# A change to a kernel

A Trainium2 kernel in raw Bass. Each change is traced through the code before it is run; then its result is given, and at the end why.

## The inputs

From the reference program:

~~~python
D_MODEL = 2048
BATCH = 1
SEQ = 256
DEPTH = 2
N_MIXERS = 2
NORM_EPS = 1e-6
GLA_HEADS = 4
GLA_QK = D_MODEL // 2
GLA_V = D_MODEL
GLA_DK = GLA_QK // GLA_HEADS
GLA_DV = GLA_V // GLA_HEADS
GLA_GATE_RANK = 16
GLA_GATE_TAU = 16.0
GLA_CHUNK = 64
GLA_IN = 2 * GLA_QK + 2 * GLA_V + GLA_GATE_RANK
MLA_HEADS = 16
MLA_Q_RANK = 512
MLA_KV_RANK = 512
MLA_NOPE = 128
MLA_ROPE = 64
MLA_V = 128
MLA_WIDTH = MLA_HEADS * MLA_V
MLA_IN = MLA_Q_RANK + MLA_KV_RANK + MLA_ROPE + MLA_WIDTH
ROPE_THETA = 10000.0
Q_BLOCK = 128
DEPTH_2 = 1
NSA_HEADS = 8
NSA_KV_HEADS = 2
NSA_GROUP = NSA_HEADS // NSA_KV_HEADS
HEAD_DIM = 128
NSA_DIM = NSA_HEADS * HEAD_DIM
NSA_KV_DIM = NSA_KV_HEADS * HEAD_DIM
CMP_BLOCK = 32
CMP_STRIDE = 16
SEL_BLOCK = 64
SEL_TOPK = 16
WINDOW = 512
WIN_Q_BLOCK = 128
SEL_Q_BLOCK = 64
FORCE_SCORE = 1e9
DN_HEADS = 8
DN_HEAD_DIM = 128
DN_DIM = DN_HEADS * DN_HEAD_DIM
DN_CHUNK = 64
CONV_K = 4
D_FF = -(-(8 * D_MODEL) // (3 * 256)) * 256
NEG_INF = -1e30
def setup_inputs(seed=0):
    out = dict(first_inputs(seed))
    for name, value in second_inputs(seed + 1).items():
        if name != "x":
            out[name + "_2"] = value
    return out
def setup_inputs(seed=0):
    import zlib
    import numpy as np
    out = dict(_drawn_inputs(seed))
    spreads = {}
    factors = {'norm1_w_2': 8.0,
     'dn_norm_w_2': 8.0,
     'cmp_pe_k_2': 41.469,
     'cmp_w1_k_2': 2.915,
     'cmp_w2_k_2': 2.987,
     'cmp_pe_v_2': 200.0,
     'norm2_w_2': 17.622,
     'norm_f_w_2': 22.086}
    for name, (base, spread) in spreads.items():
        noise = np.random.default_rng([zlib.crc32(name.encode()), seed]).standard_normal(out[name].shape)
        drawn = base * np.exp(spread * noise) if base else spread * noise
        out[name] = __import__('jax').numpy.asarray(drawn.astype(out[name].dtype))
    for name, factor in factors.items():
        out[name] = (out[name] * factor).astype(out[name].dtype)
    return out
~~~

## The kernel

This version passes the check below. Parts that the changes do not touch are left out, as marked.

~~~python
from contextlib import ExitStack
import numpy as np
import concourse.bass as bass
from concourse import mybir
from concourse.alu_op_type import AluOpType as ALU
F32 = mybir.dt.float32
F32R = mybir.dt.float32r
I32 = mybir.dt.int32
ACT = mybir.ActivationFunctionType
AX = mybir.AxisListType.X
ds = bass.ds
P = 128
S = 256
NT = S // P
D = 2048
KD = D // P
EPS = 1e-6
# ... lines 18 to 22 left out
W = 512
HIDDEN = -1e30
GLA_H, GLA_DK, GLA_DV, GLA_RANK, GLA_TAU = 4, 256, 512, 16, 16.0
GLA_QK, GLA_V = GLA_H * GLA_DK, GLA_H * GLA_DV
MLA_H, MLA_RANK, NOPE, ROPE = 16, 512, 128, 64
MLA_SCALE = float(NOPE + ROPE) ** -0.5
LATENT = 2 * MLA_RANK + ROPE
HD = 128
NSA_H, NSA_KV, NSA_G = 8, 2, 4
# ... lines 32 to 35 left out
DN_H = 8
# ... lines 37 to 42 left out
    upto = same & (i[:, None] <= i[None, :])
    after = same & (i[:, None] > i[None, :])
# ... lines 45 to 67 left out
def program(nc, A):
    with ExitStack() as ctx:
        def sb(name, shape, dt=F32):
            return ctx.enter_context(nc.sbuf_tensor(name, shape, dt))
        def sem(name):
            return ctx.enter_context(nc.semaphore(name))
        X = sb("residual", [P, NT, D])
        with nc.sbuf_tensor("hidden_T_high", [P, KD, S], F32R) as high, \
                nc.sbuf_tensor("hidden_T_low", [P, KD, S], F32R) as low:
            HT = (high, low)
        spare = sb("spare", [P, 2 * KD * S])
# ... lines 79 to 85 left out
        proj = sb("projections", [P, 13600])
        scr = sb("scratch", [P, 9216])
        gate_stage = sb("gate_stage", [P, 2, NT, W])
        extra = sb("extra", [P, 4096])
        gates_dram = nc.dram_tensor("merge_gates", (P, 2 * D // W, NT * W), F32, kind="Internal").ap()
        ps = ctx.enter_context(nc.psum_tensor("banks", [P, 8, 512], F32))
# ... lines 92 to 99 left out
        small = {}
# ... lines 101 to 113 left out
        ident, upto, after, ones = C("ident"), C("upto"), C("after"), C("ones")
        v_step, a_step = sem("vector_step"), sem("scalar_step")
        steps = {"v": 0, "a": 0}
        def V(ins):
            steps["v"] += 1
            ins.then_inc(v_step, 1)
            nc.vector.wait_ge(v_step, steps["v"])
        def Sc(ins):
# ... lines 122 to 127 stand in the diff
        high_ready, low_ready, split_used = sem("weights_high_ready"), sem("weights_low_ready"), sem("split_weights_used")
# ... lines 129 to 133 left out
        class Product:
# ... lines 135 to 150 left out
            def over(self, eng, body, peel_last=False):
                body(0)
                end = self.rounds - (1 if peel_last else 0)
                if end > 2:
                    with eng.Fori(1, end) as i:
                        body(i)
                elif end == 2:
                    body(1)
                if peel_last and self.rounds > 1:
                    body(self.rounds - 1)
# ... lines 161 to 184 left out
            def split(self, eng, i, n, k):
# ... lines 186 to 189 left out
                if eng is nc.scalar:
# ... lines 191 to 194 left out
                    nc.scalar.copy(hi, raw).then_inc(high_ready, 1)
# ... lines 196 to 249 left out
            def tensor(self, pe):
                def body(i):
                    c = self.chunk0
                    for n, (w, kt, _, _, width, acts, turned) in enumerate(self.chunks):
                        if not (isinstance(i, int) and c + i * len(self.chunks) < 2):
                            pe.wait_ge(chunk_evicted[c % 2], i * (len(self.chunks) // 2) + c // 2)
                        b = 2 * (c % 2)
                        if self.native:
                            for k0 in range(0, kt, SLOT_K):
                                u, _ = self.place_of(n, k0)
                                pe.wait_ge(landed[u % SLOTS], 16 * (u // SLOTS + 1))
                                acts(ring[:, u % SLOTS, :, :], k0, b).then_inc(native_used, 1)
                            c += 1
                            continue
                        for k in range(kt):
                            self.multiply(pe, i, n, k, b)
                        c += 1
                self.over(pe, body)
            def wait_done(self, eng, i, n):
                if self.native:
                    eng.wait_ge(native_used, self.native0 + sum(c[1] for c in self.chunks[:n + 1]) // SLOT_K)
                else:
                    _, q = self.place_of(n, self.chunks[n][1])
                    eng.wait_ge(split_used, i * self.tiles + q)
            def wait_evicted(self, eng):
                end = self.chunk0 + len(self.chunks) * self.rounds
                eng.wait_ge(chunk_evicted[0], (end + 1) // 2)
                if end > 1:
                    eng.wait_ge(chunk_evicted[1], end // 2)
            def run(self, eng, which=(), body_of=None, after=None, side=iter(())):
                def body(i):
                    final = isinstance(i, int) and i == self.rounds - 1
                    for n, chunk in enumerate(self.chunks):
                        if not self.native:
                            for k in range(PARTS, chunk[1]):
                                self.split(eng, i, n, k)
                                next(side, None)
                            if n + 1 < len(self.chunks):
                                for k in range(PARTS):
                                    self.split(eng, i, n + 1, k)
                            elif not final:
                                for k in range(PARTS):
                                    self.split(eng, i + 1, 0, k)
                            elif after is not None:
                                after.prime(eng)
                        if n in which:
                            self.wait_done(eng, i, n)
# ... lines 297 to 308 left out
        def evict_wide(prod, dst, off, after=None, side=iter(())):
            per = len(prod.chunks)
            def body(i, n, b):
                for t in range(NT):
                    last = nc.scalar.copy(dst[:, t, piece(i, per * W, off + n * W, W)], ps[:, b + t, :])
                return last
            prod.run(nc.scalar, range(per), body, after, side)
        def evict_tail(prod, dst, off, n, after=None, side=iter(())):
# ... lines 317 to 323 left out
        squares, inverse, rooted = sem("norm_squares"), sem("norm_inverse"), sem("norm_rooted")
        scaled = [sem("norm_scaled_by_scalar"), sem("norm_scaled_by_vector")]
        chunk_squared = sem("chunk_squared")
        class Turn:
# ... lines 328 to 335 left out
            def tensor(self, pe):
                for g, (tiles, _) in enumerate(self.groups):
                    if g >= 4:
                        pe.wait_ge(copied_out[g % 2], self.out0[g % 2] + (g - 4) // 2 + 1)
                    for src, col in tiles:
                        rows, width = src.shape[0], src.shape[1]
                        last = pe.transpose(ps[0:width, 4 + g % 4, col:col + rows], src, ident[0:rows, 0:rows])
                    last.then_inc(turned, 1)
# ... lines 344 to 358 left out
            def scalar(self):
                self.copies(nc.scalar, 1)
            def wait(self, eng):
                eng.wait_ge(copied_out[0], self.out0[0] + (len(self.groups) + 1) // 2)
                if len(self.groups) > 1:
                    eng.wait_ge(copied_out[1], self.out0[1] + len(self.groups) // 2)
# ... lines 365 to 375 left out
        class Halve:
# ... lines 377 to 382 left out
            def tensor(self, pe):
                for g in range(self.n):
                    if g >= 4:
                        pe.wait_ge(low_out, self.first + g - 3)
                    for kk in range(2):
                        for t in range(NT):
                            o = kk * S + t * P
                            last = pe.transpose(ps[:, 4 + g % 4, o:o + P], self.src(t, 2 * g + kk), ident)
                    last.then_inc(turned, 1)
            def scalar(self):
                for g in range(self.n):
                    nc.scalar.wait_ge(turned, self.turned0 + g + 1)
                    for kk in range(2):
                        k = 2 * g + kk
                        x = ps[:, 4 + g % 4, kk * S:(kk + 1) * S]
                        last = nc.scalar.copy(self.dst(k)[0], x) if self.gain is None else \
                            nc.scalar.activation(self.dst(k)[0], x, ACT.Copy, scale=self.gain(k))
                    last.then_inc(high_out, 1)
# ... lines 401 to 411 left out
            def wait(self, eng):
                eng.wait_ge(low_out, self.first + self.n)
        class Norm:
# ... lines 415 to 419 left out
            def scalar(self, ready=None):
                if self.sums is None:
                    for t in range(NT):
                        if ready is not None:
                            nc.scalar.wait_ge(*ready(t))
                        Sc(nc.scalar.activation(self.junk, self.src(t), ACT.Square, accum_out=self.rstd[:, t:t + 1]))
                nc.scalar.sem_inc(squares, 1)
                nc.scalar.wait_ge(inverse, self.nth)
                Sc(nc.scalar.activation(self.rstd, self.rstd, ACT.Sqrt))
                nc.scalar.sem_inc(rooted, 1)
                if self.dst is not None:
                    Sc(nc.scalar.activation(self.dst(0), self.src(0), ACT.Copy, scale=self.rstd[:, 0:1]))
                nc.scalar.sem_inc(scaled[0], 1)
            def vector(self):
                nc.vector.wait_ge(squares, self.nth)
# ... lines 435 to 443 left out
            def wait(self, eng):
                for n in range(NT):
                    eng.wait_ge(scaled[n], self.nth)
        def view(buf, off, *dims):
            n = int(np.prod(dims))
            v = buf[:, off:off + n]
            if len(dims) == 2:
                return v.rearrange("p (a b) -> p a b", a=dims[0])
            if len(dims) == 3:
                return v.rearrange("p (a b c) -> p a b c", a=dims[0], b=dims[1])
            if len(dims) == 4:
                return v.rearrange("p (a b c d) -> p a b c d", a=dims[0], b=dims[1], c=dims[2])
            return v
        def junk_q():
            return extra[:, 2304:2304 + MLA_RANK]
        class Attention:
# ... lines 460 to 523 left out
            def scalar(self, fill=nothing):
                for h in range(self.h):
# ... lines 526 to 539 left out
                    nc.scalar.copy(self.pt[:, h % 2, :], ps[:, 6, 0:3 * P]).then_inc(self.copied, 1)
# ... lines 541 to 548 left out
        g_proj = view(proj, 0, NT, 6160)
        G_K, G_V, G_G, G_LOW = GLA_QK, 2 * GLA_QK, 2 * GLA_QK + GLA_V, 2 * GLA_QK + 2 * GLA_V
# ... lines 551 to 557 left out
        sums = view(stat, 24, NT, D // W)
        def square_chunk(t, j, src):
            Sc(nc.scalar.activation(ps[:, 4, :], src, ACT.Square, accum_out=sums[:, t, j:j + 1]))
        def x_norm(name, gain, sums=None):
# ... lines 562 to 571 left out
        la = view(scr, 0, NT, GLA_QK)
        tmp_a = view(scr, 2048, NT, GLA_QK)
# ... lines 574 to 580 left out
        g_o = view(proj, 0, NT, 6160)[:, :, 0:D]
# ... lines 582 to 584 left out
        gst_r = stat[:, 8:16]
# ... lines 586 to 590 left out
        gk_exp, gk_dec = sem("gla_gate_exp"), sem("gla_decay_ready")
        gk_abs = sem("gla_gate_abs")
        cum_done, cum_exp, cum_free = sem("gla_cumulated"), sem("gla_cumulated_exp"), sem("gla_cumulated_used")
        groups = []
# ... lines 595 to 607 left out
        go_done, go_out = sem("gla_output_done"), sem("gla_output_evicted")
        gs_done, gs_out = sem("gla_update_done"), sem("gla_state_ready")
        gate_act = sem("gla_gate_activated")
        gn_sq, gn_inv, gn_rs, gn_out = sem("gla_norm_squares"), sem("gla_norm_inverse"), sem("gla_norm_ready"), sem("gla_gated")
        turn_go = Halve(lambda t, k: g_o[:, t, k * P:(k + 1) * P], KD, hidden)
        prod_gla_out = wide(A["w_gla_out"], KD, 4, 0, hidden)
        def gla_tensor(pe):
            prod_gla_low.wait_evicted(pe)
            turn_low.tensor(pe)
            turn_low.wait(pe)
            for t in range(NT):
                for n in range(2):
# ... lines 620 to 627 stand in the diff
            last.then_inc(cum_done, 1)
            pe.wait_ge(cum_free, 2)
            for k in range(8):
                for t in range(NT):
                    last = pe.matmul(ps[:, 0, k * NCH + 2 * t:k * NCH + 2 * t + 2], la[:, t, k * P:(k + 1) * P],
# ... lines 633 to 637 left out
            turn_qk.wait(pe)
# ... lines 639 to 641 left out
            for t in range(NT):
                for par in range(2):
# ... lines 644 to 655 left out
                    if par == 0:
                        for h in range(GLA_H):
# ... lines 658 to 669 left out
                            if t == 1:
                                pe.wait_ge(go_out, h + 1)
# ... lines 672 to 681 left out
                            last.then_inc(go_done, 1)
# ... lines 683 to 692 stand in the diff
                for n in range(2):
                    e = tmp_a[:, t, n * W:(n + 1) * W]
# ... lines 695 to 701 stand in the diff
            turn_qk.scalar()
            for t in range(NT):
                Sc(act.activation(g_proj[:, t, G_G:G_G + GLA_V], g_proj[:, t, G_G:G_G + GLA_V], ACT.Silu))
            act.sem_inc(gate_act, 1)
# ... lines 706 to 721 stand in the diff
            prod_gla_low.wait_evicted(v)
# ... lines 723 to 726 left out
            for t in range(NT):
# ... lines 728 to 743 stand in the diff
                    V(v.scalar_tensor_tensor(out=q, in0=q, scalar=float(GLA_DK) ** -0.5, in1=ps[:, 2 * t + n, :],
                                             op0=ALU.mult, op1=ALU.mult))
                    V(v.tensor_tensor(keT_tmp[:, 0:W], k, ps[:, 4 + 2 * t + n, :], ALU.mult))
                    V(v.tensor_tensor(k, k, tmp_a[:, t, c], ALU.mult))
# ... lines 748 to 754 left out
            for t in range(NT):
                for par in range(2):
# ... lines 757 to 770 left out
                    if par == 0:
                        for h in range(GLA_H):
                            a = t * GLA_H + h
# ... lines 774 to 794 stand in the diff
        M_G = LATENT
# ... lines 796 to 804 stand in the diff
        m_krT = extra[:, 2048:2048 + S]
        m_kT = view(proj, 6272, MLA_H, S)
        m_buf = proj[:, 10368:13600]
# ... lines 808 to 817 left out
        prod_q = Product([(A["w_qb"], 4, n * W, 0, W, hidden, False) for n in range(6)])
        prod_kv = wide(A["w_kvb"], 4, 8, 0, lambda k: hidden(4 + k))
        q_turned = turn_tokens("mla_q", lambda t, k: m_q[:, t, k * 192:k * 192 + NOPE], MLA_H, m_qT)
# ... lines 821 to 824 left out
        angles, tables, rotated, m_gate = (sem("mla_" + n) for n in ("angles", "tables", "rotated", "gate_activated"))
# ... lines 826 to 839 left out
        prod_mla_out = wide(A["w_mla_out"], KD, 4, 0, hidden)
# ... lines 841 to 874 left out
        def mla_rotate():
            v = nc.vector
            v.wait_ge(tables, 1)
            prod_q.wait_evicted(v)
            H2 = ROPE // 2
            for t in range(NT):
                q = m_q[:, t, :].rearrange("p (h d) -> p h d", h=MLA_H)
                out = m_qr[:, t, :].rearrange("p (h d) -> p h d", h=MLA_H)
# ... lines 883 to 893 stand in the diff
        O_DN = O_G + 3 * NSA_H
        O_Z = O_DN + 3 * DN_H * HD
        O_AB = O_Z + DN_H * HD
        O_M = O_AB + 2 * DN_H
        z_tok = view(proj, 0, NT, DN_H * HD)
        n_g = view(proj, 2048, NT, 3 * NSA_H)
        d_ab = view(proj, 2096, NT, 2 * DN_H)
# ... lines 901 to 903 left out
        convd = raw[:, :, 0:S]
# ... lines 905 to 908 left out
        n_buf = scr[:, 6144:8464]
# ... lines 910 to 924 left out
        prod_ng = Product([(A["w_in2"], KD, O_G, 0, 3 * NSA_H, hidden, False)])
        prod_z = wide(A["w_in2"], KD, 2, O_Z, hidden)
# ... lines 927 to 945 left out
        groups = turn_tokens("nsa_unused", lambda t, k: n_qkv[:, t, k * P:(k + 1) * P], NSA_H, lambda k: n_qT[:, k, :]).groups
# ... lines 947 to 950 left out
        turn_n = Turn("nsa_qk", groups)
# ... lines 952 to 963 left out
        def nsa_finish(h, bank, inv):
            which, hh = h // NSA_H, h % NSA_H
            for t in range(NT):
                g = n_g[:, t, 3 * hh + 1 + which:3 * hh + 2 + which]
                V(nc.vector.tensor_tensor(c_fac[:, t:t + 1], inv[:, t:t + 1], g, ALU.mult))
                o = n_qkv[:, t, hh * HD:(hh + 1) * HD]
                V(nc.vector.scalar_tensor_tensor(out=o, in0=ps[:, bank, t * P:(t + 1) * P], scalar=c_fac[:, t:t + 1],
                                                 in1=o, op0=ALU.mult, op1=ALU.add))
        attend2 = Attention("nsa", 2 * NSA_H, nsa_parts, nsa_value, NSA_SCALE, n_buf, nsa_finish)
        turn_no = Halve(lambda t, k: n_qkv[:, t, k * P:(k + 1) * P], NSA_H, hidden)
# ... lines 974 to 981 stand in the diff
            pe.wait_ge(c_keys, 1)
# ... lines 983 to 987 left out
            last.then_inc(c_scored, 1)
# ... lines 989 to 994 stand in the diff
                                     c_v[:, 4 * n:4 * n + 4, :].rearrange("p h d -> p (h d)"), start=True, stop=True)
# ... lines 996 to 1000 left out
        def nsa_scalar():
# ... lines 1002 to 1011 stand in the diff
# ... lines 1012 to 1014 left out
        def nsa_rotate():
            v = nc.vector
            cos, sin = (C(n).rearrange("p (t f) -> p t f", t=NT) for n in ("cos2", "sin2"))
            prod_n.wait_evicted(v)
            H2 = HD // 2
            for t in range(NT):
                q = n_qkv[:, t, 0:NQ].rearrange("p (h d) -> p h d", h=NSA_H)
                sets = [(q, NSA_H)]
                for idx in (0, 2, 4):
                    o = NQ + 2 * idx * HD
                    sets.append((n_qkv[:, t, o:o + 2 * HD].rearrange("p (h d) -> p h d", h=2), 2))
                for x, n in sets:
                    t1, t2 = (n_tmp[:, j, 0:n * H2].rearrange("p (h d) -> p h d", h=n) for j in range(2))
                    c, s = (over(a[:, t:t + 1, :], [P, n, H2]) for a in (cos, sin))
                    rotate(x[:, :, 0:H2], x[:, :, H2:], c, s, t1, t2, x[:, :, 0:H2], x[:, :, H2:])
                    yield
            v.sem_inc(n_rot, 1)
# ... lines 1032 to 1037 stand in the diff
                pe_t = small["cmp_pe"][:, j * CMP_BLOCK:(j + 1) * CMP_BLOCK].unsqueeze(2)
                for hk in range(NSA_KV):
                    base = n_kT[:, j, hk, 0:NCMP * CMP_STRIDE].rearrange("p (c r) -> p r c", r=CMP_STRIDE)
                    next_ = n_kT[:, j, hk, CMP_STRIDE:(NCMP + 1) * CMP_STRIDE].rearrange("p (c r) -> p r c", r=CMP_STRIDE)
                    for half, src in enumerate((base, next_)):
                        r = slice(half * CMP_STRIDE, (half + 1) * CMP_STRIDE)
                        V(v.tensor_tensor(n_blk[:, j, r, hk * NCMP:(hk + 1) * NCMP], src,
# ... lines 1045 to 1050 stand in the diff
            prod_cmp.wait_evicted(v)
            V(v.tensor_tensor(c_u, c_h, c_h, ALU.mult))
            V(v.tensor_scalar(c_u, c_u, GELU_A, 1.0, ALU.mult, ALU.add))
# ... lines 1054 to 1102 left out
        def mats(n):
            return view(scr, n * NM * P, NM, P) if n < 8 else view(proj, base + (n - 8) * NM * P, NM, P)
        (d_u0, d_ct, d_er, d_dt, d_at, d_lt, d_x, d_xt, d_kg, d_kd, d_vb) = (mats(n) for n in range(11))
# ... lines 1106 to 1119 stand in the diff
            "row_inputs", "rows", "row_exps", "clamped", "decay_ready", "products", "systems_ready", "tokens"))
# ... lines 1121 to 1137 left out
            return part_of(a, hf).rearrange("p (h t) n -> p h t n", t=NT)
# ... lines 1139 to 1153 stand in the diff
                for hf in HALVES:
                    pe.wait_ge(b_rows, 2 * bt + hf + 1)
                    for m in ms(hf):
                        pe.matmul(BANK(0)[:, m, :], ones, d_u0[:, m, :], start=True, stop=True)
                        last = pe.matmul(BANK(2)[:, m, :], ones, d_ct[:, m, :], start=True, stop=True)
                    last.then_inc(b_rowed, 1)
                if bt == 0:
                    pe.wait_ge(l2_done, 1)
# ... lines 1162 to 1224 left out
                    last.then_inc(b_in, 1)
                pe.wait_ge(b_fin, bt + 1)
# ... lines 1227 to 1261 stand in the diff
                    Sc(act.activation(part_of(d_er, hf), part_of(BANK(0), hf), ACT.Exp))
                    act.sem_inc(b_erow, 1)
                for hf in HALVES:
                    act.wait_ge(b_clamped, 2 * bt + hf + 1)
                    Sc(act.activation(part_of(d_dt, hf), part_of(d_dt, hf), ACT.Exp))
# ... lines 1267 to 1290 left out
                Sc(act.activation(d_nst, d_nst, ACT.Sqrt))
                act.sem_inc(b_nrs, 1)
# ... lines 1293 to 1299 stand in the diff
            prod_dn.wait_evicted(v)
            cw = small["conv"]
            for f in range(3 * DN_H):
                if f >= 4:
                    v.wait_ge(conv_act, f - 3)
                t = conv_tmp[:, f % 4, :]
                V(v.tensor_scalar(t, raw[:, f, 0:S], cw[:, CONV_K * f:CONV_K * f + 1], None, ALU.mult))
                for j in range(1, CONV_K):
                    V(v.scalar_tensor_tensor(out=t, in0=raw[:, f, j:j + S], scalar=cw[:, CONV_K * f + j:CONV_K * f + j + 1],
                                             in1=t, op0=ALU.mult, op1=ALU.add))
                v.sem_inc(conv_done, 1)
                yield
        def conv_scalar():
            for _ in range(2):
                yield
            for f in range(3 * DN_H):
                nc.scalar.wait_ge(conv_done, f + 1)
                nc.scalar.activation(convd[:, f, :], conv_tmp[:, f % 4, :], ACT.Silu).then_inc(conv_act, 1)
# ... lines 1318 to 1343 stand in the diff
            for bt in range(DN_H // HB):
                def col(a, hf):
                    h = bt * HB + hf * H2
                    return over(a[:, :, h:h + H2].rearrange("p t h -> p h t").unsqueeze(3), wide4)
# ... lines 1348 to 1442 left out
                turn_do[bt].wait(v)
# ... lines 1444 to 1461 left out
        def merge_scalar(after):
            act = nc.scalar
            pr = prod_up
            for i in range(pr.rounds):
                for n in range(2):
# ... lines 1467 to 1470 left out
                    act.activation(gates_of(i)[n], gates_of(i)[n], ACT.Sigmoid).then_inc(gates_bounded, 1)
# ... lines 1472 to 1542 left out
        def add_residual(prod, after=None):
# ... lines 1544 to 1577 left out
        def square_residual(prod, after=None):
# ... lines 1579 to 1592 left out
        def _(sp):
# ... lines 1594 to 1603 left out
        def _(pool):
            pool.dma_start(const[:, :], A["const"]).then_inc(s_first, 16)
            pool.dma_start(small["l0_pre"][:, :], A["small"]["l0_pre"]).then_inc(s_first, 16)
# ... lines 1607 to 1630 left out
        def _(act):
# ... lines 1632 to 1647 left out
            evict_tail(prod_mla_tail, m_proj, 3072, 64, prod_q)
            prod_mla_tail.wait_evicted(act)
            norm_q.scalar()
            norm_kv.scalar()
# ... lines 1652 to 1663 stand in the diff
            act.dma_start(gain_row, A["l1_post"].to_broadcast([P, D])).then_inc(s_row[1], 16)
            square_product(prod_mla_out, 1, prod_dn)
# ... lines 1666 to 1669 left out
            def to_raw(i, n, b):
                for t in range(2):
# ... lines 1672 to 1678 stand in the diff
            evict_tail(prod_ab, d_ab, 0, 2 * DN_H, None, conv)
            for _ in conv:
                pass
# ... lines 1682 to 1695 left out
        def _(v):
# ... lines 1697 to 1709 left out
            prod_mla.run(v, after=prod_mla_tail)
            prod_mla_tail.run(v, after=prod_q)
            norm_q.vector()
            norm_kv.vector()
# ... lines 1714 to 1723 stand in the diff
            v.sem_inc(m_done, 1)
            turn_mo.vector()
            post_vector(prod_mla_out, post1, 1, prod_dn)
            norm2.vector()
            turn2.vector()
# ... lines 1729 to 1739 stand in the diff
                pass
# ... lines 1741 to 1757 left out
        def _(pe):
            pe.wait_ge(s_first, 32)
            norm0.wait(pe)
            turn0.tensor(pe)
            turn0.wait(pe)
# ... lines 1763 to 1768 left out
            turn_go.wait(pe)
            prod_gla_out.tensor(pe)
            norm1.wait(pe)
            turn1.tensor(pe)
            turn1.wait(pe)
            prod_mla.tensor(pe)
            prod_mla_tail.tensor(pe)
            norm_kv.wait(pe)
            turn_cq.tensor(pe)
            turn_cq.wait(pe)
# ... lines 1779 to 1790 stand in the diff
            attend.tensor(pe)
            pe.wait_ge(m_done, 1)
            turn_mo.tensor(pe)
            turn_mo.wait(pe)
            prod_mla_out.tensor(pe)
            norm2.wait(pe)
            turn2.tensor(pe)
            turn2.wait(pe)
# ... lines 1799 to 1801 left out
            turn_no.wait(pe)
# ... lines 1803 to 1806 left out
            turn_mix.wait(pe)
            prod_o.tensor(pe)
            norm3.wait(pe)
            turn3.tensor(pe)
            turn3.wait(pe)
# ... lines 1812 to 1814 left out
def kernel(**inputs):
# ... lines 1816 to 1822 left out
    conv = a["conv_w_2"][0, :, 0, :]
    small = {
# ... lines 1825 to 1857 left out
    A["out"] = nc.dram_tensor("out_y", (S, D), F32, kind="ExternalOutput").ap()
# ... lines 1859 to 1861 left out
~~~

## The check

Each version is built for the chip and then run in the instruction-level simulator with its race detector on. The run must end, and the outputs must be finite and agree with the reference within bounds. A version can fail by a data race, a semaphore race, a deadlock, NaN or inf, wrong values, a read of memory that it has not written, or a refusal by the build. The simulator fills memory that was never written with NaN and refuses most reads of bytes that still belong to an earlier tile.

## Change 1, to the kernel above

~~~diff
--- before.py
+++ after.py
@@ -122,6 +122,10 @@
             steps["a"] += 1
             ins.then_inc(a_step, 1)
             nc.scalar.wait_ge(a_step, steps["a"])
+        def every(n, pieces):
+            for _ in pieces:
+                for _ in range(n):
+                    yield
         def nothing():
             pass
         landed = [sem(f"weights_landed_{n}") for n in range(SLOTS)]
@@ -620,8 +624,8 @@
                     last = pe.matmul(ps[:, 2 * t + n, :], lowT[0:GLA_RANK, t * P:(t + 1) * P],
                                      gk2[:, n * W:(n + 1) * W], start=True, stop=True)
             last.then_inc(gk_done, 1)
-            pe.wait_ge(gk_dec, 1)
-            for t in range(NT):
+            for t in range(NT):
+                pe.wait_ge(gk_dec, t + 1)
                 for n in range(2):
                     pe.matmul(ps[:, 2 * t + n, :], upto, la[:, t, n * W:(n + 1) * W], start=True, stop=True)
                     last = pe.matmul(ps[:, 4 + 2 * t + n, :], after, la[:, t, n * W:(n + 1) * W], start=True, stop=True)
@@ -683,10 +687,12 @@
         def gla_scalar():
             turn_low.scalar()
             act = nc.scalar
-            act.wait_ge(gk_abs, 1)
-            Sc(act.activation(tmp_a, tmp_a, ACT.Exp, scale=-1.0))
-            Sc(act.activation(tmp_a, tmp_a, ACT.Ln, bias=1.0))
-            act.sem_inc(gk_exp, 1)
+            for t in range(NT):
+                act.wait_ge(gk_abs, t + 1)
+                Sc(act.activation(tmp_a[:, t, :], tmp_a[:, t, :], ACT.Exp, scale=-1.0))
+            for t in range(NT):
+                Sc(act.activation(tmp_a[:, t, :], tmp_a[:, t, :], ACT.Ln, bias=1.0))
+                act.sem_inc(gk_exp, 1)
             act.wait_ge(cum_done, 1)
             act.wait_ge(gk_used, 1)
             for t in range(NT):
@@ -695,7 +701,7 @@
                     Sc(act.activation(e, ps[:, 2 * t + n, :], ACT.Exp, scale=-1.0))
                     Sc(act.activation(ps[:, 2 * t + n, :], ps[:, 2 * t + n, :], ACT.Exp))
                     Sc(act.activation(ps[:, 4 + 2 * t + n, :], ps[:, 4 + 2 * t + n, :], ACT.Exp))
-            act.sem_inc(cum_exp, 1)
+                    act.sem_inc(cum_exp, 1)
             act.wait_ge(dl_done, 1)
             Sc(act.activation(dlT, ps[:, 0, 0:8 * NCH].rearrange("p (k c) -> p k c", k=8), ACT.Exp))
             act.sem_inc(dl_ready, 1)
@@ -706,16 +712,15 @@
             for t in range(NT):
                 for h in range(GLA_H):
                     act.wait_ge(go_done, t * GLA_H + h + 1)
-                    act.copy(g_o[:, t, h * GLA_DV:(h + 1) * GLA_DV], ps[:, h, :]).then_inc(go_out, 1)
-            act.wait_ge(go_out, NT * GLA_H)
-            for t in range(NT):
-                for h in range(GLA_H):
-                    Sc(act.activation(tmp_a[:, 0, 0:GLA_DV], g_o[:, t, h * GLA_DV:(h + 1) * GLA_DV], ACT.Square,
+                    Sc(act.copy(g_o[:, t, h * GLA_DV:(h + 1) * GLA_DV], ps[:, h, :]))
+                    act.sem_inc(go_out, 1)
+                    Sc(act.activation(g_junk, g_o[:, t, h * GLA_DV:(h + 1) * GLA_DV], ACT.Square,
                                       accum_out=gst_r[:, t * GLA_H + h:t * GLA_H + h + 1]))
-            act.sem_inc(gn_sq, 1)
-            act.wait_ge(gn_inv, 1)
-            Sc(act.activation(gst_r, gst_r, ACT.Sqrt))
-            act.sem_inc(gn_rs, 1)
+                act.sem_inc(gn_sq, 1)
+                act.wait_ge(gn_inv, t + 1)
+                r = gst_r[:, t * GLA_H:(t + 1) * GLA_H]
+                Sc(act.activation(r, r, ACT.Sqrt))
+                act.sem_inc(gn_rs, 1)
             turn_go.scalar()
         def gla_vector():
             v = nc.vector
@@ -728,16 +733,19 @@
                 for n in range(2):
                     V(v.tensor_tensor(la[:, t, n * W:(n + 1) * W], ps[:, 2 * t + n, :],
                                       small["gla_bias"][:, n * W:(n + 1) * W], ALU.add))
-            V(v.scalar_tensor_tensor(out=tmp_a, in0=la, scalar=-1.0, in1=la, op0=ALU.mult, op1=ALU.max))
-            v.sem_inc(gk_abs, 1)
+                V(v.scalar_tensor_tensor(out=tmp_a[:, t, :], in0=la[:, t, :], scalar=-1.0, in1=la[:, t, :],
+                                         op0=ALU.mult, op1=ALU.max))
+                v.sem_inc(gk_abs, 1)
             V(v.tensor_scalar(la, la, 0.0, 1.0 / GLA_TAU, ALU.min, ALU.mult))
-            v.wait_ge(gk_exp, 1)
-            V(v.scalar_tensor_tensor(out=la, in0=tmp_a, scalar=-1.0 / GLA_TAU, in1=la, op0=ALU.mult, op1=ALU.add))
-            v.sem_inc(gk_dec, 1)
+            for t in range(NT):
+                v.wait_ge(gk_exp, t + 1)
+                V(v.scalar_tensor_tensor(out=la[:, t, :], in0=tmp_a[:, t, :], scalar=-1.0 / GLA_TAU, in1=la[:, t, :],
+                                         op0=ALU.mult, op1=ALU.add))
+                v.sem_inc(gk_dec, 1)
             v.sem_inc(gk_used, 1)
-            v.wait_ge(cum_exp, 1)
             for t in range(NT):
                 for n in range(2):
+                    v.wait_ge(cum_exp, 2 * t + n + 1)
                     c = slice(n * W, (n + 1) * W)
                     q = g_proj[:, t, n * W:(n + 1) * W]
                     k = g_proj[:, t, G_K + n * W:G_K + (n + 1) * W]
@@ -774,21 +782,25 @@
                             v.wait_ge(ga_done, a + 1)
                             V(v.tensor_tensor(gAT[:, a % 2, :], ps[:, 4 + a % 2, 0:P], upto, ALU.mult))
                             v.sem_inc(ga_masked, 1)
-            v.wait_ge(gn_sq, 1)
-            V(v.tensor_scalar(gst_r, gst_r, 1.0 / GLA_DV, EPS, ALU.mult, ALU.add))
-            V(v.reciprocal(gst_r, gst_r))
-            v.sem_inc(gn_inv, 1)
-            v.wait_ge(gn_rs, 1)
-            v.wait_ge(gate_act, 1)
-            for t in range(NT):
+                        v.wait_ge(gate_act, 1)
+                        gate = g_proj[:, t, G_G:G_G + GLA_V].rearrange("p (h d) -> p h d", h=GLA_H)
+                        V(v.tensor_tensor(gate, gate, over(small["gla_onorm"].unsqueeze(1), [P, GLA_H, GLA_DV]), ALU.mult))
+            for t in range(NT):
+                v.wait_ge(gn_sq, t + 1)
+                r = gst_r[:, t * GLA_H:(t + 1) * GLA_H]
+                V(v.tensor_scalar(r, r, 1.0 / GLA_DV, EPS, ALU.mult, ALU.add))
+                V(v.reciprocal(r, r))
+                v.sem_inc(gn_inv, 1)
+                v.wait_ge(gn_rs, t + 1)
                 for h in range(GLA_H):
-                    o = g_o[:, t, h * GLA_DV:(h + 1) * GLA_DV]
-                    V(v.scalar_tensor_tensor(out=o, in0=o, scalar=gst_r[:, t * GLA_H + h:t * GLA_H + h + 1],
-                                             in1=small["gla_onorm"][:, :], op0=ALU.mult, op1=ALU.mult))
-                V(v.tensor_tensor(g_o[:, t, :], g_o[:, t, :], g_proj[:, t, G_G:G_G + GLA_V], ALU.mult))
+                    c = slice(h * GLA_DV, (h + 1) * GLA_DV)
+                    gate = g_proj[:, t, G_G + h * GLA_DV:G_G + (h + 1) * GLA_DV]
+                    V(v.scalar_tensor_tensor(out=g_o[:, t, c], in0=g_o[:, t, c], scalar=gst_r[:, t * GLA_H + h:t * GLA_H + h + 1],
+                                             in1=gate, op0=ALU.mult, op1=ALU.mult))
             v.sem_inc(gn_out, 1)
             turn_go.vector()
         keT_tmp = extra[:, 0:W]
+        g_junk = scr[:, 0:GLA_DV]
         def over(ap, shape):
             return ap.to_broadcast(shape)
         m_proj = view(proj, 0, NT, 3136)
@@ -796,9 +808,9 @@
         m_q = view(proj, 6272, NT, 3072)
         m_kv = view(scr, 0, NT, 2 * D)
         m_norm = view(scr, 6144, NT, 2, MLA_RANK)
-        m_qr = view(scr, 0, NT, MLA_H * ROPE)
-        m_tmp = view(scr, 2048, 2, NT, MLA_H * ROPE // 2)
-        m_kr = view(scr, 4096, NT, 2 * ROPE)
+        m_qr = gate_stage.rearrange("p a t n -> p (a t n)").rearrange("p (t n) -> p t n", t=NT)
+        m_tmp = view(extra, 0, 2, NT, MLA_H * ROPE // 2)
+        m_kr = view(extra, 3072, NT, 2 * ROPE)
         m_angle = view(scr, 4352, 4, NT, ROPE // 2)
         m_qT = lambda h: view(spare, 2048 + 4096 * (h // 8), 8, S)[:, h % 8, :]
         m_qrT = view(extra, 0, MLA_H // 2, S)
@@ -883,11 +895,13 @@
                 t1, t2 = (m_tmp[:, j, t, :].rearrange("p (h d) -> p h d", h=MLA_H) for j in range(2))
                 c, s = (over(tab[:, j, t:t + 1, :], [P, MLA_H, H2]) for j in range(2))
                 rotate(q[:, :, NOPE:NOPE + H2], q[:, :, NOPE + H2:], c, s, t1, t2, out[:, :, 0:H2], out[:, :, H2:])
+                yield
                 k = m_proj[:, t, 2 * MLA_RANK:2 * MLA_RANK + ROPE]
                 kr = m_kr[:, t, :]
                 rotate(k[:, 0:H2], k[:, H2:], tab[:, 0, t, :], tab[:, 1, t, :], m_tmp[:, 0, t, 0:H2], m_tmp[:, 1, t, 0:H2],
                        kr[:, 0:H2], kr[:, H2:ROPE])
                 V(v.tensor_copy(kr[:, ROPE:], kr[:, 0:ROPE]))
+                yield
             v.sem_inc(rotated, 1)
         NQ, NKVW = NSA_H * HD, 6 * NSA_KV * HD
         O_G = NQ + NKVW
@@ -974,8 +988,10 @@
         def nsa_tensor(pe):
             pe.wait_ge(n_rot, 1)
             turn_n.tensor(pe)
+            prepare_sums(pe)
             pe.wait_ge(blk_ready, 1)
             prod_cmp.tensor(pe)
+            prepare_cumulated(pe)
             pe.wait_ge(c_act, 1)
             pe.matmul(ps[:, 4, 0:NSA_KV * CPAD], w2k[:, :], c_g[:, 0, :, :].rearrange("p a b -> p (a b)"), start=True, stop=True)
             pe.matmul(ps[:, 5, 0:HD], c_gx.rearrange("p h c -> p (h c)"), w2v[:, :], start=True, stop=True).then_inc(c_proj, 1)
@@ -989,6 +1005,7 @@
             pe.wait_ge(c_probs, 1)
             turn_cp.tensor(pe)
             turn_cp.wait(pe)
+            pe.wait_ge(ab_cexp, 1)
             for t in range(NT):
                 for n in range(2):
                     last = pe.matmul(ps[:, 4 + 2 * t + n, :], c_pT[:, t, :],
@@ -1002,10 +1019,14 @@
             act = nc.scalar
             Sc(act.activation(n_g, n_g, ACT.Sigmoid))
             act.sem_inc(n_gates, 1)
+            prepare_squares(range(4))
             turn_n.scalar()
+            prepare_squares(range(4, DN_H))
+            prepare_roots()
             act.wait_ge(c_lin, 1)
             Sc(act.activation(c_u, c_u, ACT.Tanh, scale=GELU_C))
             act.sem_inc(c_tanh, 1)
+            prepare_exps()
             prod_gates.prime(act)
             act.wait_ge(c_centred, 1)
             Sc(act.activation(c_p, c_s, ACT.Exp))
@@ -1032,6 +1053,7 @@
         def nsa_vector():
             v = nc.vector
             prod_ab.wait_evicted(v)
+            prepare_logits()
             turn_n.vector()
             turn_n.wait(v)
             for j in range(2):
@@ -1045,6 +1067,7 @@
                                           over(pe_t[:, r, :], [P, CMP_STRIDE, NCMP]), ALU.add))
             v.sem_inc(blk_ready, 1)
             V(v.memset(c_g, 0.0))
+            prepare_heads()
             def copy_hidden(i, n, b):
                 return v.tensor_copy(c_h[:, n, :], ps[:, b, 0:NSA_KV * NCMP])
             prod_cmp.run(v, range(2), copy_hidden)
@@ -1106,14 +1129,13 @@
         d_vn, d_os = d_u0, d_ct
         d_s = view(proj, 5200, HB, HD)
         d_uu, d_w = d_dt, d_lt
-        d_sq = view(proj, 5712, 2, S)
-        d_st = view(proj, 6736, 8, NT, DN_H)
+        d_st = view(spare, 6144, 8, NT, DN_H)
         d_beta, d_dec, d_gc, d_egc, d_eleft, d_t0, d_t1, d_bg = (d_st[:, n] for n in range(8))
         d_eps = small_eps[:, :]
         d_nst = stat[:, 16:16 + NM]
         pad_ready = sem("dn_pad_ready")
         conv_done, conv_act = sem("dn_convolved"), sem("dn_conv_activated")
-        l2_sq, l2_sum, l2_inv = (sem("l2_" + n) for n in ("squares", "sums", "inverted"))
+        l2_sq, l2_sum, l2_log, l2_inv = (sem("l2_" + n) for n in ("squares", "sums", "logarithms", "inverted"))
         ab_abs, ab_exp, ab_dec, ab_cum, ab_cexp = (sem("dn_" + n) for n in ("abs", "softplus", "decays", "cumulated", "decay_exps"))
         l2_done = sem("dn_normalised")
         (b_rows, b_rowed, b_erow, b_clamped, b_dexp, b_kk, b_lt, b_tok) = (sem("dn_" + n) for n in (
@@ -1139,15 +1161,6 @@
         def scanned(hf, n):
             return ps[:, SCAN[hf] + n, 0:HB // 2 * P].rearrange("p (h n) -> p h n", n=P)
         def dn_tensor(pe):
-            for g in range(DN_H):
-                pe.wait_ge(l2_sq, g + 1)
-                pe.matmul(ps[:, g, :], ones, d_sq2(g), start=True, stop=True).then_inc(l2_sum, 1)
-            pe.wait_ge(ab_dec, 1)
-            pe.wait_ge(l2_inv, 1)
-            for t in range(NT):
-                pe.matmul(ps[:, 0, t * 8:t * 8 + 8], upto, d_dec[:, t, :], start=True, stop=True)
-                last = pe.matmul(ps[:, 0, 16 + t * 8:24 + t * 8], after, d_dec[:, t, :], start=True, stop=True)
-            last.then_inc(ab_cum, 1)
             for bt in range(DN_H // HB):
                 def kq(which, m):
                     return convd[:, which * DN_H + bt * HB + m // NT, (m % NT) * P:(m % NT + 1) * P]
@@ -1227,35 +1240,76 @@
                 turn_do[bt].tensor(pe)
                 turn_do[bt].wait(pe)
         def d_sq2(g):
-            return (d_sq if g % 2 == 0 else d_sqb).rearrange("p a n -> p (a n)")
-        d_sqb = view(proj, 6224, 2, S)
+            return view(spare, 4096 + g % 4 * 512, 512)
+        L2_BANK = (4, 5, 6, 7, 1, 3, 4, 5)
+        def prepare_sums(pe):
+            turn_n.wait(pe)
+            for g in range(DN_H):
+                pe.wait_ge(l2_sq, g + 1)
+                if g >= 6:
+                    pe.wait_ge(l2_log, g - 5)
+                pe.matmul(ps[:, L2_BANK[g], :], ones, d_sq2(g), start=True, stop=True).then_inc(l2_sum, 1)
+        def prepare_cumulated(pe):
+            pe.wait_ge(ab_dec, 1)
+            for t in range(NT):
+                pe.matmul(ps[:, 7, t * 8:t * 8 + 8], upto, d_dec[:, t, :], start=True, stop=True)
+                last = pe.matmul(ps[:, 7, 16 + t * 8:24 + t * 8], after, d_dec[:, t, :], start=True, stop=True)
+            last.then_inc(ab_cum, 1)
+        def prepare_squares(groups):
+            act = nc.scalar
+            for g in groups:
+                if g >= 4:
+                    act.wait_ge(l2_sum, g - 3)
+                Sc(act.activation(d_sq2(g).rearrange("p (a n) -> p a n", a=2), convd[:, 2 * g:2 * g + 2, :], ACT.Square))
+                act.sem_inc(l2_sq, 1)
+        def prepare_roots():
+            act = nc.scalar
+            act.wait_ge(ab_abs, 1)
+            for g in range(DN_H):
+                act.wait_ge(l2_sum, g + 1)
+                Sc(act.activation(d_rt(g).rearrange("p a n -> p (a n)"), ps[:, L2_BANK[g], :], ACT.Ln, bias=d_eps))
+                act.sem_inc(l2_log, 1)
+            Sc(act.activation(d_t0, d_t0, ACT.Exp, scale=-1.0))
+            Sc(act.activation(small_alog[:, :], small["alog"][:, :], ACT.Exp))
+            for g in range(DN_H):
+                Sc(act.activation(d_rt(g), d_rt(g), ACT.Exp, scale=-0.5))
+                act.sem_inc(l2_inv, 1)
+            Sc(act.activation(d_t0, d_t0, ACT.Ln, bias=1.0))
+            act.sem_inc(ab_exp, 1)
+        def prepare_exps():
+            act = nc.scalar
+            act.wait_ge(ab_cum, 1)
+            Sc(act.copy(d_gc, ps[:, 7, 0:16].rearrange("p (t h) -> p t h", t=NT)))
+            Sc(act.activation(d_egc, ps[:, 7, 0:16].rearrange("p (t h) -> p t h", t=NT), ACT.Exp))
+            Sc(act.activation(d_eleft, ps[:, 7, 16:32].rearrange("p (t h) -> p t h", t=NT), ACT.Exp))
+            act.sem_inc(ab_cexp, 1)
+        def prepare_logits():
+            v = nc.vector
+            V(v.memset(d_eps, EPS))
+            for t in range(NT):
+                V(v.tensor_tensor(d_t1[:, t, :], d_ab[:, t, 0:DN_H], small["dt_bias"][:, :], ALU.add))
+            V(v.scalar_tensor_tensor(out=d_t0, in0=d_t1, scalar=-1.0, in1=d_t1, op0=ALU.mult, op1=ALU.max))
+            v.sem_inc(ab_abs, 1)
+        def prepare_heads():
+            v = nc.vector
+            for g in range(DN_H):
+                v.wait_ge(l2_inv, g + 1)
+                x = convd[:, 2 * g:2 * g + 2, :]
+                V(v.scalar_tensor_tensor(out=x, in0=x, scalar=float(HD) ** -0.5 if g < 4 else 1.0, in1=d_rt(g),
+                                         op0=ALU.mult, op1=ALU.mult))
+            v.sem_inc(l2_done, 1)
+            v.wait_ge(ab_exp, 1)
+            V(v.scalar_tensor_tensor(out=d_t0, in0=d_t1, scalar=0.0, in1=d_t0, op0=ALU.max, op1=ALU.add))
+            for t in range(NT):
+                V(v.scalar_tensor_tensor(out=d_dec[:, t, :], in0=d_t0[:, t, :], scalar=-1.0, in1=small_alog[:, :],
+                                         op0=ALU.mult, op1=ALU.mult))
+            v.sem_inc(ab_dec, 1)
         def dn_scalar():
             act = nc.scalar
             act.wait_ge(pad_ready, 2)
+            Sc(act.activation(d_beta, d_ab[:, :, DN_H:], ACT.Sigmoid))
             act.sem_inc(dn_begun, 1)
-            for g in range(DN_H):
-                if g >= 2:
-                    act.wait_ge(l2_sum, g - 1)
-                Sc(act.activation(d_sq2(g).rearrange("p (a n) -> p a n", a=2), convd[:, 2 * g:2 * g + 2, :], ACT.Square))
-                act.sem_inc(l2_sq, 1)
             Sc(act.activation(z_tok, z_tok, ACT.Silu))
-            Sc(act.activation(d_beta, d_ab[:, :, DN_H:], ACT.Sigmoid))
-            act.wait_ge(ab_abs, 1)
-            Sc(act.activation(d_t0, d_t0, ACT.Exp, scale=-1.0))
-            Sc(act.activation(small_alog[:, :], small["alog"][:, :], ACT.Exp))
-            Sc(act.activation(d_t0, d_t0, ACT.Ln, bias=1.0))
-            act.sem_inc(ab_exp, 1)
-            act.wait_ge(l2_sum, DN_H)
-            for g in range(DN_H):
-                Sc(act.activation(d_rt(g).rearrange("p a n -> p (a n)"), ps[:, g, :], ACT.Ln, bias=d_eps))
-            for g in range(DN_H):
-                Sc(act.activation(d_rt(g), d_rt(g), ACT.Exp, scale=-0.5))
-                act.sem_inc(l2_inv, 1)
-            act.wait_ge(ab_cum, 1)
-            Sc(act.copy(d_gc, ps[:, 0, 0:16].rearrange("p (t h) -> p t h", t=NT)))
-            Sc(act.activation(d_egc, ps[:, 0, 0:16].rearrange("p (t h) -> p t h", t=NT), ACT.Exp))
-            Sc(act.activation(d_eleft, ps[:, 0, 16:32].rearrange("p (t h) -> p t h", t=NT), ACT.Exp))
-            act.sem_inc(ab_cexp, 1)
             for bt in range(DN_H // HB):
                 for hf in HALVES:
                     act.wait_ge(b_rowed, 2 * bt + hf + 1)
@@ -1293,7 +1347,7 @@
                 turn_do[bt].scalar()
         small_alog = sb("dn_decay_rate", [P, DN_H])
         def d_rt(g):
-            return view(scr, g * 512, 2, S)
+            return view(spare, g * 512, 2, S)
         dn_begun = sem("dn_begun")
         def conv_vector():
             v = nc.vector
@@ -1318,26 +1372,8 @@
                 yield
         def dn_vector():
             v = nc.vector
-            V(v.memset(d_eps, EPS))
             v.sem_inc(pad_ready, 1)
             v.wait_ge(dn_begun, 1)
-            for t in range(NT):
-                V(v.tensor_tensor(d_t1[:, t, :], d_ab[:, t, 0:DN_H], small["dt_bias"][:, :], ALU.add))
-            V(v.scalar_tensor_tensor(out=d_t0, in0=d_t1, scalar=-1.0, in1=d_t1, op0=ALU.mult, op1=ALU.max))
-            v.sem_inc(ab_abs, 1)
-            v.wait_ge(ab_exp, 1)
-            V(v.scalar_tensor_tensor(out=d_t0, in0=d_t1, scalar=0.0, in1=d_t0, op0=ALU.max, op1=ALU.add))
-            for t in range(NT):
-                V(v.scalar_tensor_tensor(out=d_dec[:, t, :], in0=d_t0[:, t, :], scalar=-1.0, in1=small_alog[:, :],
-                                         op0=ALU.mult, op1=ALU.mult))
-            v.sem_inc(ab_dec, 1)
-            for g in range(DN_H):
-                v.wait_ge(l2_inv, g + 1)
-                x = convd[:, 2 * g:2 * g + 2, :]
-                V(v.scalar_tensor_tensor(out=x, in0=x, scalar=float(HD) ** -0.5 if g < 4 else 1.0, in1=d_rt(g),
-                                         op0=ALU.mult, op1=ALU.mult))
-            v.sem_inc(l2_done, 1)
-            v.wait_ge(ab_cexp, 1)
             V(v.tensor_tensor(d_bg, d_beta, d_egc, ALU.mult))
             H2 = HB // 2
             wide4 = [P, H2, NT, P]
@@ -1652,12 +1688,12 @@
             turn_cq.scalar()
             turn_ckv.scalar()
             evict_wide(prod_q, m_q, 0, prod_kv)
+            q_turned.scalar()
             for t in range(NT):
                 Sc(act.activation(m_proj[:, t, M_G:M_G + D], m_proj[:, t, M_G:M_G + D], ACT.Silu))
             act.sem_inc(m_gate, 1)
-            q_turned.scalar()
+            evict_wide(prod_kv, m_kv, 0, prod_mla_out)
             qr_turned.scalar()
-            evict_wide(prod_kv, m_kv, 0, prod_mla_out)
             k_turned.scalar()
             attend.scalar()
             turn_mo.scalar()
@@ -1672,7 +1708,7 @@
                     last = act.copy(raw[:, piece(i, 8, 4 * n + 2 * t, 2), CONV_K - 1:], two(b, t))
                 return last
             prod_dn.run(act, range(2), to_raw, prod_n)
-            conv = conv_scalar()
+            conv = every(3, conv_scalar())
             evict_wide(prod_n, n_qkv, 0, prod_ng, conv)
             evict_tail(prod_ng, n_g, 0, 3 * NSA_H, prod_z, conv)
             evict_wide(prod_z, z_tok, 0, prod_ab, conv)
@@ -1714,10 +1750,12 @@
             turn_cq.vector()
             turn_ckv.vector()
             prod_q.run(v, after=prod_kv)
-            mla_rotate()
             q_turned.vector()
+            rotary = every(5, mla_rotate())
+            prod_kv.run(v, after=prod_mla_out, side=rotary)
+            for _ in rotary:
+                pass
             qr_turned.vector()
-            prod_kv.run(v, after=prod_mla_out)
             k_turned.vector()
             v.wait_ge(m_gate, 1)
             attend.vector()
@@ -1729,11 +1767,11 @@
             V(v.memset(raw[:, :, 0:CONV_K - 1], 0.0))
             v.sem_inc(pad_ready, 1)
             prod_dn.run(v, after=prod_n)
-            conv, rotary = conv_vector(), nsa_rotate()
+            conv, rotary = every(3, conv_vector()), every(7, nsa_rotate())
             prod_n.run(v, after=prod_ng, side=conv)
-            prod_ng.run(v, after=prod_z, side=conv)
             for _ in conv:
                 pass
+            prod_ng.run(v, after=prod_z, side=rotary)
             prod_z.run(v, after=prod_ab, side=rotary)
             prod_ab.run(v, side=rotary)
             for _ in rotary:
@@ -1779,12 +1817,13 @@
             turn_ckv.tensor(pe)
             turn_ckv.wait(pe)
             prod_q.tensor(pe)
-            pe.wait_ge(rotated, 1)
+            prod_q.wait_evicted(pe)
             q_turned.tensor(pe)
             q_turned.wait(pe)
+            prod_kv.tensor(pe)
+            pe.wait_ge(rotated, 1)
             qr_turned.tensor(pe)
             qr_turned.wait(pe)
-            prod_kv.tensor(pe)
             prod_kv.wait_evicted(pe)
             k_turned.tensor(pe)
             k_turned.wait(pe)
~~~

### Trace

**Step 1. Hunks in order.**
- `every`: spaces out generator pieces.
- GLA PE: `gk_dec` waited per `t`.
- GLA scalar: `gk_abs`, `gk_exp` per `t`; `cum_exp` per (t,n); `go_out` after a waited copy; squares into `g_junk`; `gn_sq`/`gn_inv`/`gn_rs` per `t`.
- GLA vector: matching waits; gate times `gla_onorm` inside `par == 0`.
- `g_junk` = scr 0..511.
- MLA: `m_qr` to `gate_stage`, `m_tmp` to extra 0..2047, `m_kr` to extra 3072..3327; `mla_rotate` becomes a generator.
- NSA PE, scalar, vector: the DeltaNet preparation is inserted.
- DN: `d_st` to spare 6144..6271, `d_sq2` to spare 4096..6143, `d_rt` to spare 0..4095; banks 4,5,6,7,1,3,4,5 and 7; new `l2_log`; `dn_*` lose those parts.
- Streams: q/kv order, `every(3)`, `every(5)`, `every(7)`.

**Step 2. GLA gate pipeline.** For t=0 the vector adds bias from banks 0,1, writes `tmp_a[:,0]`, and `gk_abs`=1. Scalar Exp runs per t, then Ln, with `gk_exp` 1 then 2. Vector scales all of `la` before waiting `gk_exp`, and raises `gk_dec`=1 after `la[:,0]`. PE then writes banks 0,1,4,5. Is some bank still being read? The bias reads of all four banks precede the whole-`la` `tensor_scalar` in waited vector order, so `gk_dec` closes it. With `cum_exp`, the vector handles banks 0,4 while scalar handles 1,5; the banks differ, so there is no collision.

**Step 3. GLA norm: a deadlock?** Scalar, after four copies for t=0, has `go_out`=4 and waits `gn_inv`≥1. Vector raises that only after both t of its chunk loop. PE at t=1 needs `go_out`≥h+1, at most 4, already given. Vector's `gate_act` comes from scalar before the first `go_done` wait. The chain ends. `g_junk` lies over `la[:,0]`, whose last printed readers are the cumulation and decay matmuls, before any `go_done`. The product silu × onorm × o × r is algebraically unchanged; the onorm broadcast [P,1,512] to [P,4,512] is shaped correctly.

**Step 4. MLA reorder.** PE: `prod_q.wait_evicted`, `q_turned`, `prod_kv`, `rotated`, `qr_turned`, `k_turned`. Scalar: `q_turned`, Silu, evict kv, `qr_turned`. Vector: `q_turned`, kv splits with rotary, `qr_turned`. The orders agree. `m_kv` covers scr 0..8191, and the three moved buffers leave it. `m_qrT` shares extra 0..2047 with `m_tmp`, but PE waits `rotated` before turning. `m_kT` overlays `m_q` (proj 6272 on); `k_turned` follows both uses. Two places rest on lines left out: where `tab` lives (`m_angle` stays at scr 4352, inside `m_kv`), and whether `wide(...,8,...)` uses rounds, since a side piece emitted inside `Fori` would repeat. With eight unrolled chunks and two late splits each, pieces fall at calls 1, 6, 11 and 16, which suits `every(5)`. Neither is decided by print.

**Step 5. Convolution spacing.** Vector piece f sits at call 3f+1, scalar piece f at 3f+7 because of its two empty yields. Vector f waits `conv_act` f-3, that is scalar piece f-4 at call 3f-5; scalar f waits vector f. Each looks six calls back, so no cycle arises. Draining vector conv before `prod_ng.run` needs only scalar work that does not depend on later splits.

**Step 6. NSA/DN synchronisation.** Scalar squares g=0..3, turns, then g=4..7 after `l2_sum`≥g-3, so each of the four `d_sq2` slots is free. PE sums g=6,7 wait `l2_log`≥1,2 before reusing banks 4,5. Native `prod_cmp` chunks use banks 0 and 2, away from 1 and 3. Vector `prepare_heads` waits `l2_inv` 1..8, then `ab_exp`, and gives `ab_dec`. PE writes bank 7 after that, and scalar reads it after `ab_cum`. PE gains `ab_cexp` before writing banks 4..7 again. The removed vector wait on `ab_cexp` is covered: scalar does `prepare_exps` and the waited `d_beta` before `dn_begun`. Ordering holds.

**Step 7. Whose bytes are in `spare`?** `high` and `low` ([P,16,256] each) are allocated, leave their `with`, and `spare` of 8192 columns follows: the transposed hidden state is spare 0..4095 (high) and 4096..8191 (low). `m_qT` at 2048+4096·(h//8) fits that: it takes k=8..15 while only k=0..7 are live. After `prod_ab` is evicted, is hidden dead? `O_M = O_AB + 2 * DN_H` is a further column range of `w_in2`, the weight whose other printed products use `hidden`. `merge_gates` has 2·D/W = 8 pieces, parked in DRAM. `prod_gates.prime(act)` stands in `nsa_scalar` after `prepare_exps()`, so that product still has to run. A gate product over `w_in2` contracts all KD=16 tiles of the normalised input, and no other printed buffer holds it.

By then the squares fill 4096..6143 (low k=0..7), `d_rt` fills 0..4095 (all of high), and `d_st` takes part of low k=8. Before the change these sat in scr and proj and were written in the DN phase. The definition of `prod_gates` is left out, but every printed sign names hidden. Its matmuls would then read logarithms, inverse norms and squares as activations. The reads follow by semaphore, so this is not a race, and the bytes are written, so it is not an unwritten read. Sigmoid keeps the gates finite.

**Step 8. A second overlap in the same bytes.** `turn_no` writes hidden k=0..7 before the DN loop. `merge_scalar` runs two chunks per round, which suggests NSA in k=0..7 and DN in k=8..15. In that layout `turn_do[0]` would write hidden k=8, whose low half is spare 6144..6399, over `d_st` at 6144..6271. Round bt=1 then reads `d_beta`, `d_gc` and others through `col`. That destination is left out too. If so, the result is again finite wrong numbers.

**Step 9. Weighing.** The synchronisation closes where it can be traced. The strongest fault is the reuse of `spare` while the gate product still needs hidden, met on every schedule, with the `d_st` overlap behind it. The `tab` and `Fori` questions stay open. The forecast is a run that ends with finite outputs outside the bounds.

Verdict before the run: it gives wrong values (chance of passing: 36 in 100).

### Result

The version read memory that it had not written, or went out of bounds.

~~~text
RuntimeError: Attempt to read data for sbuf tensor hidden_T_high (id: 7) accessed memory that's potentially conflicting with
  - spare (line 71, 
~~~

## Trying a fix

Step 7 found it: hidden_T_high is read after d_rt, through spare, took its bytes. The message is cut after "line 71", probably the sb helper's allocation line. The preparation needs homes outside hidden: PSUM in place, gate_stage, and a 128-column tensor; the last also removes step 8's overlap.

~~~diff
--- before.py
+++ after.py
@@ -1130,5 +1130,5 @@
         d_s = view(proj, 5200, HB, HD)
         d_uu, d_w = d_dt, d_lt
-        d_st = view(spare, 6144, 8, NT, DN_H)
+        d_st = view(sb("dn_prepared", [P, 8 * NT * DN_H]), 0, 8, NT, DN_H)
         d_beta, d_dec, d_gc, d_egc, d_eleft, d_t0, d_t1, d_bg = (d_st[:, n] for n in range(8))
         d_eps = small_eps[:, :]
@@ -1136,5 +1136,5 @@
         pad_ready = sem("dn_pad_ready")
         conv_done, conv_act = sem("dn_convolved"), sem("dn_conv_activated")
-        l2_sq, l2_sum, l2_log, l2_inv = (sem("l2_" + n) for n in ("squares", "sums", "logarithms", "inverted"))
+        l2_sq, l2_sum, l2_used, l2_inv = (sem("l2_" + n) for n in ("squares", "sums", "used", "inverted"))
         ab_abs, ab_exp, ab_dec, ab_cum, ab_cexp = (sem("dn_" + n) for n in ("abs", "softplus", "decays", "cumulated", "decay_exps"))
         l2_done = sem("dn_normalised")
@@ -1241,5 +1241,5 @@
                 turn_do[bt].wait(pe)
         def d_sq2(g):
-            return view(spare, 4096 + g % 4 * 512, 512)
+            return gate_stage[:, g % 4 // 2, g % 2, :]
         L2_BANK = (4, 5, 6, 7, 1, 3, 4, 5)
         def prepare_sums(pe):
@@ -1248,5 +1248,5 @@
                 pe.wait_ge(l2_sq, g + 1)
                 if g >= 6:
-                    pe.wait_ge(l2_log, g - 5)
+                    pe.wait_ge(l2_used, g - 5)
                 pe.matmul(ps[:, L2_BANK[g], :], ones, d_sq2(g), start=True, stop=True).then_inc(l2_sum, 1)
         def prepare_cumulated(pe):
@@ -1266,13 +1266,13 @@
             act = nc.scalar
             act.wait_ge(ab_abs, 1)
-            for g in range(DN_H):
-                act.wait_ge(l2_sum, g + 1)
-                Sc(act.activation(d_rt(g).rearrange("p a n -> p (a n)"), ps[:, L2_BANK[g], :], ACT.Ln, bias=d_eps))
-                act.sem_inc(l2_log, 1)
+            for wave in (range(6), range(6, DN_H)):
+                for g in wave:
+                    act.wait_ge(l2_sum, g + 1)
+                    Sc(act.activation(d_rt(g), d_rt(g), ACT.Ln, bias=d_eps))
+                for g in wave:
+                    Sc(act.activation(d_rt(g), d_rt(g), ACT.Exp, scale=-0.5))
+                    act.sem_inc(l2_inv, 1)
             Sc(act.activation(d_t0, d_t0, ACT.Exp, scale=-1.0))
             Sc(act.activation(small_alog[:, :], small["alog"][:, :], ACT.Exp))
-            for g in range(DN_H):
-                Sc(act.activation(d_rt(g), d_rt(g), ACT.Exp, scale=-0.5))
-                act.sem_inc(l2_inv, 1)
             Sc(act.activation(d_t0, d_t0, ACT.Ln, bias=1.0))
             act.sem_inc(ab_exp, 1)
@@ -1298,4 +1298,5 @@
                 V(v.scalar_tensor_tensor(out=x, in0=x, scalar=float(HD) ** -0.5 if g < 4 else 1.0, in1=d_rt(g),
                                          op0=ALU.mult, op1=ALU.mult))
+                v.sem_inc(l2_used, 1)
             v.sem_inc(l2_done, 1)
             v.wait_ge(ab_exp, 1)
@@ -1348,5 +1349,5 @@
         small_alog = sb("dn_decay_rate", [P, DN_H])
         def d_rt(g):
-            return view(spare, g * 512, 2, S)
+            return ps[:, L2_BANK[g], :].rearrange("p (a n) -> p a n", a=2)
         dn_begun = sem("dn_begun")
         def conv_vector():
~~~

No preparation buffer lies in spare any longer, so hidden survives for the gate product. Sums 6 and 7 reuse banks 4 and 5 only after the vector has read groups 0 and 1; scalar finishes six groups first, so no cycle forms. Risks: 512 more bytes per partition of SBUF, an unprinted early use of gate_stage, a compression product that touches banks 1 or 3, and faults hidden behind the first, such as the MLA tables or side pieces. Chance of passing: 66 in 100.

The patched version passed the check.

The run confirms that with the preparation out of `spare` the check passes; it was not run on a chip, and it does not name the refused reader. The patch cures the fault. It adds an order: sums 6 and 7, and so `prod_cmp.tensor(pe)` behind them, now wait for the first two groups of `prepare_heads`. That `gate_stage` is free then was a guess at left-out lines. No hunk was run alone.

## Why change 1 failed

The rule is the check's own: most reads are refused where the bytes still belong to another tensor. `high` and `low` leave their `with` before `spare` is allocated, so `spare` takes their columns. Before the change nothing of the preparation lay there, so no wait was needed for the last read of the hidden state.

A chip would be harmed (not run): the activations are physically overwritten, so a product that reads them would use inverse norms in the high part. The logarithms are gone by then, because the `Exp` in `prepare_roots` replaces them in place before `prod_gates.prime(act)`; Step 7 wrongly lists them among the operands.

The trace in hindsight. Step 7 found the cause but drew the wrong outcome: "the bytes are written, so it is not an unwritten read". It assumed that only unwritten bytes are refused, while the check's text also names bytes of an earlier tile. The failure therefore came at the read, before any value was compared. Steps 8 and 9 repeat the mistake.

Step 4's "two late splits each" depends on `PARTS`, which is not printed, so its claim that the calls suit `every(5)` was unsupported.

Step 8's second overlap, `d_st` on spare 6144..6271, is absent from the patched version, where `d_st` has a tensor of its own. Whether it would have struck cannot be told, since it was not run alone and the destination of `turn_do` is left out.

Step 6's "PE gains `ab_cexp` before writing banks 4..7 again" is not exact. The matmuls into banks 4 and 5 after `c_act`, and `turn_cp.tensor(pe)`, stand before that wait. The two matmuls are ordered after the `Ln` reads by `ab_dec`, which the vector engine raises only after `l2_inv` has reached 8, so they do no harm.

To carry over. When scratch moves into a buffer that reuses another tensor's bytes, find the reads through the old name. If one follows the new write, and those bytes have not been written again through the old name in between, expect this checker, which refuses most such reads, to refuse it before any value is compared.
